# A change to a kernel

A Trainium2 kernel in raw Bass. Each change is traced through the code before it is run; then its result is given, and at the end why.

## The inputs

From the reference program:

~~~python
D_MODEL = 1024
BATCH = 1
SEQ = 512
DEPTH = 2
GRID_W = 64
CTX_LEN = 256
HEAD_DIM = 64
N_MIXERS = 4
GROUP_HEADS = D_MODEL // (N_MIXERS * HEAD_DIM)
GROUP_WIDTH = GROUP_HEADS * HEAD_DIM
KV_HEADS = GROUP_HEADS // 2
KV_WIDTH = KV_HEADS * HEAD_DIM
Q_BLOCK = 128
WINDOW = 128
ROPE_THETA = 10000.0
GLA_DK = HEAD_DIM // 2
GLA_KW = GROUP_HEADS * GLA_DK
GLA_GATE_RANK = 16
GLA_GATE_TAU = 16.0
GLA_CHUNK = 64
MLSTM_CHUNK = 64
D_FF = 4 * D_MODEL
N_MOD = 6
EPS = 1e-6
NEG = -1e30
IN_SPLITS = (GROUP_WIDTH, KV_WIDTH, KV_WIDTH,
             GROUP_WIDTH, KV_WIDTH, KV_WIDTH,
             GLA_KW, GLA_KW, GROUP_WIDTH, GROUP_WIDTH, 2 * GLA_GATE_RANK,
             GROUP_WIDTH, GROUP_WIDTH, GROUP_WIDTH, GROUP_WIDTH,
             2 * GROUP_HEADS, 2 * GROUP_HEADS)
IN_WIDTH = sum(IN_SPLITS)
kernel_name = 'hybrid_parallel_heads_dit_block'
_drawn_inputs = setup_inputs
def setup_inputs(seed: int = 0) -> dict:
    key = jax.random.key(seed)
    ks = jax.random.split(key, 24)
    f32 = jnp.float32
    nrm = lambda k, shape, s: jax.random.normal(k, shape, f32) * s
    D = D_MODEL
    return {
        'x': nrm(ks[0], (BATCH, SEQ, D), 1.0),
        'c': nrm(ks[1], (BATCH, D), 1.0),
        'ctx': nrm(ks[2], (BATCH, CTX_LEN, D), 1.0),
        'c_ctx': nrm(ks[3], (D,), 1.0),
        'w_mod': nrm(ks[4], (DEPTH, D, N_MOD * D), 0.5 * D ** -0.5),
        'b_mod': nrm(ks[5], (DEPTH, N_MOD * D), 0.02),
        'g_norm1': 1.0 + nrm(ks[6], (DEPTH, D), 0.02),
        'g_norm2': 1.0 + nrm(ks[7], (DEPTH, D), 0.02),
        'w_in': nrm(ks[8], (DEPTH, D, IN_WIDTH), D ** -0.5),
        'g_q_a': 1.0 + nrm(ks[9], (DEPTH, HEAD_DIM), 0.02),
        'g_k_a': 1.0 + nrm(ks[10], (DEPTH, HEAD_DIM), 0.02),
        'g_q_b': 1.0 + nrm(ks[11], (DEPTH, HEAD_DIM), 0.02),
        'g_k_b': 1.0 + nrm(ks[12], (DEPTH, HEAD_DIM), 0.02),
        'sink_b': nrm(ks[13], (DEPTH, GROUP_HEADS), 0.5),
        'w_gla_gate': nrm(ks[14], (DEPTH, 2, GLA_GATE_RANK, GLA_KW), GLA_GATE_RANK ** -0.5),
        'b_gla_gate': nrm(ks[15], (DEPTH, 2, GLA_KW), 0.1),
        'g_gla_out': 1.0 + nrm(ks[16], (DEPTH, HEAD_DIM), 0.02),
        'b_mlstm_i': nrm(ks[17], (DEPTH, 2, GROUP_HEADS), 0.1),
        'b_mlstm_f': 3.0 + nrm(ks[18], (DEPTH, 2, GROUP_HEADS), 0.5),
        'g_mlstm_out': 1.0 + nrm(ks[19], (DEPTH, HEAD_DIM), 0.02),
        'w_out': nrm(ks[20], (DEPTH, D, D), D ** -0.5),
        'w_mlp1': nrm(ks[21], (DEPTH, D, D_FF), D ** -0.5),
        'w_mlp2': nrm(ks[22], (DEPTH, D_FF, D), D_FF ** -0.5),
    }
def setup_inputs(seed=0):
    import zlib
    import numpy as np
    out = dict(_drawn_inputs(seed))
    spreads = {}
    factors = {'g_norm1': 6.718,
     'g_norm2': 4.381,
     'g_q_a': 8.0,
     'g_k_a': 8.0,
     'g_q_b': 8.0,
     'g_k_b': 8.0,
     'sink_b': 8.0,
     'b_gla_gate': 8.0,
     'g_gla_out': 8.0,
     'b_mlstm_i': 64.0,
     'g_mlstm_out': 64.0}
    for name, (base, spread) in spreads.items():
        noise = np.random.default_rng([zlib.crc32(name.encode()), seed]).standard_normal(out[name].shape)
        drawn = base * np.exp(spread * noise) if base else spread * noise
        out[name] = __import__('jax').numpy.asarray(drawn.astype(out[name].dtype))
    for name, factor in factors.items():
        out[name] = (out[name] * factor).astype(out[name].dtype)
    return out
~~~

## The kernel

This version passes the check below. Parts that the changes do not touch are left out, as marked.

~~~python
import numpy as np
import concourse.bass as bass
from concourse import mybir
F32 = mybir.dt.float32
F32R = mybir.dt.float32r
BF16 = mybir.dt.bfloat16
U8 = mybir.dt.uint8
ALU = mybir.AluOpType
ACT = mybir.ActivationFunctionType
AX_X = mybir.AxisListType.X
P = 128
D_MODEL = 1024
SEQ = 512
CTX = 256
T = SEQ + CTX
DEPTH = 2
GRID_W = 64
HD = 64
KD = D_MODEL // P
TILES = T // P
LAT_TILES = SEQ // P
GLA_DK = 32
GATE_RANK = 16
GLA_TAU = 16.0
# ... lines 25 to 30 left out
IN_SLOTS = 12
# ... lines 32 to 37 left out
FEATS = 13
ONE_RAW = LAYER_SLOTS + 2
G_OF = (0, 0, 1, 2, 2, 3)
GATE_SLOT = 7
Q_FEATS = (0, 1, 3, 4, 6, 8, 9)
ORDER = ((4, 5, 0, 1, 2, 3), (5, 4, 3, 2, 1, 0))
# ... lines 44 to 47 left out
C_SEL = C_SIN + SEQ
# ... lines 49 to 66 left out
    def add(self, k=1):
        self.n += k
        return self.at(0)
# ... lines 70 to 80 left out
def build(nc, x_in, ctx_in, w_big, w_mod, vecs, consts, gla_gate, rows, out):
    def place(name, off, shape, dt=F32):
        return nc.alloc_sbuf_tensor_at(name, [P] + list(shape), dt, offset=off)
    base = (nc.sbuf_base + 63) // 64 * 64
    cur = [base]
    def keep(name, shape, dt=F32):
        size = int(np.prod(shape)) * {F32: 4, F32R: 4, BF16: 2, U8: 1}[dt]
        off = cur[0]
        cur[0] += (size + 31) // 32 * 32
        return place(name, off, shape, dt)
    xT = keep("xT", [KD, T])
    raw = [keep(f"raw{r}", [KD, WC]) for r in range(2)]
    w_hi = [keep(f"w_hi{r}", [KD, WC], F32R) for r in range(2)]
    w_lo = [keep(f"w_lo{r}", [KD, WC], F32R) for r in range(2)]
    cst = keep("cst", [C_KEEP])
    ones = keep("ones", [P])
    lmask = keep("lmask", [8, P], U8)
    ident_b = keep("ident_b", [P], BF16)
    m_left = keep("m_left", [P], BF16)
    m_right = keep("m_right", [P], BF16)
    p_after = keep("p_after", [P], BF16)
    p_before = keep("p_before", [P], BF16)
    vcol = [keep("vcol0", [V_ALL]), keep("vcol1", [LV])]
    cs = keep("cs", [KD, 2])
    modt = [keep(f"modt{l}", [2 * 48]) for l in range(DEPTH)]
    gs = keep("gs", [KD, 2])
    mod_acc_at = cur[0]
# ... lines 108 to 115 left out
    es = keep("es", [2, 4])
    psum_e = keep("psum_e", [2, 4])
    rs = keep("rs", [2, 4])
    dex = keep("dex", [2, TILES])
    mp = keep("mp", [TILES])
    mend = keep("mend", [TILES])
    dec = keep("dec", [TILES])
    dcb = keep("dcb", [4, TILES])
    ms8 = keep("ms8", [TILES * 8])
    ident = cst[:, C_IDENT:C_IDENT + P]
    block = cst[:, C_BLOCK:C_BLOCK + P]
    swap = cst[:, C_SWAP:C_SWAP + P]
    cos = cst[:, C_COS:C_COS + SEQ]
    sin = cst[:, C_SIN:C_SIN + SEQ]
    sel = cst[:, C_SEL:C_SEL + 8]
    hm8 = cst[:, C_HM:C_HM + 8]
    TB = T * 4
    RH = cur[0]
    RS = RH + KD * TB
    RU = RS + KD * TB
    RV = RU + 16 * TB
# ... lines 137 to 150 left out
    tmp = [place(f"tmp{i}", RV + i * TB, [T]) for i in range(8)]
    ft = [None] * FEATS
    v_ab = place("v_ab", RU + 6 * TB, [TILES, 256])
    for i in range(6):
        ft[i] = place(f"ft{i}", RU + i * TB, [T])
    for i in range(6, FEATS):
        ft[i] = place(f"ft{i}", RU + (i + 2) * TB, [T])
    SPARE = RU + 15 * TB
    vd1 = place("vd1", RV, [TILES, 4, 65])
    sig_r = place("sig_r", RV + 6 * 260 * 4, [TILES, 256])
    vc = place("vc", RV + 6 * 260 * 4, [TILES, 256])
    ro = place("ro", RV + 6 * 516 * 4, [TILES, 512])
    yT_hi = place("yT_hi", RU, [KD, T], F32R)
    yT_lo = place("yT_lo", RU + KD * TB, [KD, T], F32R)
    hid_hi = place("hid_hi", RU, [KD, T], F32R)
    hid_lo = place("hid_lo", RU + KD * TB, [KD, T], F32R)
    gswap = place("gswap", mod_acc_at, [P])
    rab = place("rab", RS, [6, T])
    kb1 = [place(f"kb1_{m}", RS + (6 + m) * TB, [T]) for m in range(2)]
    rt = [place(f"rt{i}", RH + i * 2048, [SEQ]) for i in range(8)]
    prob = [place(f"prob{i}", RS + i * TB, [T]) for i in range(2)]
    probT = [place(f"probT{i}", RS + (2 + i) * TB, [T]) for i in range(2)]
# ... lines 173 to 179 stand in the diff
    ktc = [place(f"ktc{d}", RU + (2 + d) * TB, [T]) for d in range(2)]
    umask = place("umask", RU + 7 * TB, [2, 256])
    HT = 3 * P
    sacc = place("sacc", RU, [3, 4, P])
    eqk = [place(f"eqk{b}", RU + (2 + b) * TB, [2, HT]) for b in range(2)]
    qbd = [place(f"qbd{b}", RU + (4 + 2 * b) * TB, [3, 4, P]) for b in range(2)]
# ... lines 186 to 197 stand in the diff
    o += 2080
    t1 = place("t1", o, [2, 4, 65])
    t2 = place("t2", o + 2080, [2, 4, 65])
    hh = place("hh", o + 4160, [2, 4, 64])
    cst_d = place("cst_d", o + 6208, [2, 2, 2, 65])
    col = place("col", o + 8288, [TILES, 2, 4, 4])
# ... lines 204 to 209 stand in the diff
        return ps[:, b * 512 + a:b * 512 + a + n]
    def pair(g, a=0, n=1024):
        return bank(2 * (g % 2), a, n)
    S = {}
    def sem(name):
        if name not in S:
            S[name] = nc.alloc_semaphore(name)
        return S[name]
    def cols(j, n=1):
        return slice(j * P, (j + n) * P)
    def bc(ap, n):
        return ap.unsqueeze(2).to_broadcast([ap.shape[0], ap.shape[1], n])
# ... lines 222 to 254 left out
    def n_q(l):
        return T if l < DEPTH - 1 else SEQ
# ... lines 257 to 265 left out
    with blk:
# ... lines 267 to 341 left out
            def T_(name):
                return c.setdefault(name, Tally())
# ... lines 344 to 389 left out
        def _(act):
# ... lines 391 to 393 left out
            def T_(name):
                return c.setdefault(name, Tally())
# ... lines 396 to 417 left out
            def step(ins):
                ins.then_inc(sem("act_step"), 1)
                act.wait_ge(sem("act_step"), own.add())
# ... lines 421 to 428 left out
            def norm(l, which, n_t, x_total):
# ... lines 430 to 449 left out
                for k in range(KD):
# ... lines 451 to 458 left out
                    nc.scalar.activation(h_hi[:, k, 0:n_t], tmp[4 + k % 2][:, 0:n_t],
                                         ACT.Copy).then_inc(sem("h_hi_ready"), 1)
# ... lines 461 to 463 left out
            def in_proj(l):
                scale = {6: GLA_DK ** -0.5, 10: HD ** -0.5, 11: HD ** -0.5}
                for s in range(IN_SLOTS):
                    w = l * LAYER_SLOTS + s
                    for m in range(2):
                        g = 2 * s + m
                        if g < FEATS:
                            n = n_q(l) if g in Q_FEATS else T
                            act.wait_ge(sem("big_done"), big.add())
                            if g == 12:
                                ins = nc.scalar.activation(ft[g][:], pair(g, 0, T), ACT.Identity,
                                                           bias=lvec(l, LV_GB), scale=1.0)
                            else:
                                ins = nc.scalar.activation(ft[g][:, 0:n], pair(g, 0, n), ACT.Copy,
                                                           scale=scale.get(g, 1.0))
# ... lines 479 to 490 stand in the diff
                for i, n in enumerate(n_i):
                    nc.scalar.activation(rab[:, i, 0:n], ft[i][:, 0:n], ACT.Square).then_inc(sem("sqab_ready"), 1)
                for i, n in enumerate(n_i):
                    act.wait_ge(sem("msab_ready"), T_("msab").add())
                    nc.scalar.activation(rab[:, i, 0:n], pair(i, 0, n), ACT.Ln, bias=eps[:, 0:1],
                                         scale=1.0 / HD).then_inc(sem("lnab_done"), 1)
                for i, n in enumerate(n_i):
                    act.wait_ge(sem("lnab_done"), T_("lnab").add())
                    nc.scalar.activation(rab[:, i, 0:n], rab[:, i, 0:n], ACT.Exp,
                                         scale=-0.5).then_inc(sem("rab_ready"), 1)
            def attention(l):
# ... lines 502 to 504 left out
                def evac(u):
# ... lines 506 to 511 left out
                    nc.scalar.activation(probT[u % 2][:, 0:len(keys) * P], bank(4, 0, len(keys) * P),
                                         ACT.Copy).then_inc(sem("pt_ready"), 1)
                for u, (m, j, h) in enumerate(units):
# ... lines 515 to 519 left out
                    nc.scalar.activation(prob[u % 2][:, 0:T - lo], pair(u, lo, T - lo), ACT.Exp,
                                         bias=nb[:, jj % 2, h:h + 1], scale=HD ** -0.5,
                                         accum_out=psum_e[:, jj % 2, h:h + 1]).then_inc(sem("exp_done"), 1)
                    if m == 1 and h == 3:
                        nc.scalar.activation(es[:, jj % 2, :], se[:, jj % 2, :],
                                             ACT.Exp).then_inc(sem("es_ready"), 1)
                    if u >= 1:
                        evac(u - 1)
                evac(n - 1)
                T_("nb").add(n), T_("tr").add(n), T_("pv").add(n)
            def gla(l):
                for d in range(2):
# ... lines 532 to 538 stand in the diff
                nc.scalar.activation(ex[:], ex[:], ACT.Exp, scale=1.0 / GLA_TAU).then_inc(sem("ex_ready"), 1)
                nc.scalar.activation(dex[:], dex[:], ACT.Exp, scale=1.0 / GLA_TAU).then_inc(sem("ex_ready"), 1)
                for d in range(2):
                    act.wait_ge(sem("kt_done"), T_("kt").add())
                    nc.scalar.activation(ktc[d][:], pair(d, 0, T), ACT.Copy).then_inc(sem("ktc_ready"), 1)
                act.wait_ge(sem("kdec_ready"), T_("kdec").add(2))
                for d in range(2):
                    nc.scalar.activation(ex[:, d, :], bb[d][:], ACT.Exp,
                                         scale=1.0 / GLA_TAU).then_inc(sem("ex_ready"), 1)
                n_lev = [nt for _, nt in halves(l) for _ in range(8)]
                def level_exp(it, nt):
                    b = it % 2
                    act.wait_ge(sem("e_raw"), T_("er").add())
                    nc.scalar.activation(eqk[b][:, :, 0:nt * P], eqk[b][:, :, 0:nt * P], ACT.Exp,
                                         scale=1.0 / GLA_TAU).then_inc(sem("e_ready"), 1)
                def level_blocks(it, j0, nt):
# ... lines 555 to 559 left out
                    src = eqk[b][:, 0, 0:nt * P] if li > 0 else ft[6][:, j0 * P:(j0 + nt) * P]
# ... lines 561 to 565 left out
                for hf, (j0, nt) in enumerate(halves(l)):
# ... lines 567 to 572 left out
                        level_blocks(it, j0, nt)
                    for t in range(nt):
                        act.wait_ge(sem("oc_done"), T_("oc").add())
                        nc.scalar.activation(y[:, j0 + t, 512:768], bank(4 + (j0 + t) % 2, 0, 256),
# ... lines 577 to 597 stand in the diff
                        j = ORDER[d][s]
                        if l == DEPTH - 1 and j >= LAT_TILES:
                            continue
                        act.wait_ge(sem("mb_done"), T_("mb").add())
                        if k >= 4:
                            act.wait_ge(sem("num_done"), T_("num").n + k - 3)
                        for h in range(4):
                            ins = nc.scalar.activation(wb[s % 2][:, d, h, :], bank(d, h * P, P), ACT.Exp,
                                                       bias=col[:, j, 0, d, h:h + 1], scale=-1.0)
# ... lines 607 to 609 left out
            def finish(l):
                nj = TILES if l == 0 else LAT_TILES
                for j in range(nj):
                    nc.scalar.activation(sqy[:, j, :], y[:, j, 512:1024], ACT.Square).then_inc(sem("sqy_ready"), 1)
                act.wait_ge(sem("ms8_ready"), T_("ms8").add())
                step(nc.scalar.activation(ms8[:, 0:nj * 8], ms8[:, 0:nj * 8], ACT.Ln, bias=eps[:, 0:1],
                                          scale=1.0 / HD))
                nc.scalar.activation(ms8[:, 0:nj * 8], ms8[:, 0:nj * 8], ACT.Exp,
                                     scale=-0.5).then_inc(sem("rstd8_ready"), 1)
                for j in range(nj):
                    act.wait_ge(sem("yt_done"), T_("yt").add())
                    nc.scalar.activation(yT_hi[:, :, cols(j)], pair(j).rearrange("p (k t) -> p k t", k=KD),
                                         ACT.Copy).then_inc(sem("yt_hi"), 1)
            def mlp_quarter(l, n_t, w0, i, last):
                def hid_high(m):
                    act.wait_ge(sem("sq2_ready"), T_("sq2").add())
                    nc.scalar.activation(hid_hi[:, m, 0:n_t], tmp[2 + m % 2][:, 0:n_t],
                                         ACT.Copy).then_inc(sem("hid_hi_ready"), 1)
# ... lines 628 to 675 left out
        def _(dve):
            c = {}
            def T_(name):
                return c.setdefault(name, Tally())
            big = Tally()
            own = Tally()
            def step(ins):
                ins.then_inc(sem("dve_step"), 1)
                dve.wait_ge(sem("dve_step"), own.add())
# ... lines 685 to 743 left out
            def norm(l, which, n_t):
# ... lines 745 to 755 left out
                if l == 0 and which == 1:
                    for r in range(2):
                        dve.wait_ge(sem("mod_used"), FIRST_MODS // 2 * (r + 1))
                        v.tensor_copy(mod_rows[0:2, r * 1024:(r + 1) * 1024],
                                      ps[0:2, r * 1024:(r + 1) * 1024]).then_inc(sem("mod_rows_ready"), 1)
                    dve.wait_ge(sem("mod_cols"), 1)
                    v.tensor_tensor(modt[0][:, 0:4 * FIRST_MODS].rearrange("p (m c) -> p m c", c=2),
                                    bank(6, 0, 4 * FIRST_MODS).rearrange("p (m c) -> p m c", c=2),
                                    bc(lvec(0, LV_BMOD, 2 * FIRST_MODS), 2), ALU.add).then_inc(sem("mod_out"), 1)
# ... lines 765 to 768 left out
                def low(k):
                    dve.wait_ge(sem("h_hi_ready"), T_("hhi").add())
                    v.tensor_tensor(h_lo[:, k, 0:n_t], tmp[4 + k % 2][:, 0:n_t], h_hi[:, k, 0:n_t].bitcast(F32),
                                    ALU.subtract).then_inc(sem("h_ready"), 1)
                for k in range(KD):
                    if k >= 2:
                        dve.wait_ge(sem("h_full"), T_("hf").n + k - 1)
# ... lines 776 to 782 left out
                T_("hf").add(KD)
            def in_proj(l):
                for s in range(IN_SLOTS):
                    has_mod = mod_after(l, s) is not None
                    for m in range(2):
# ... lines 788 to 793 stand in the diff
                            gate(l, 1)
                        if g == FEATS:
                            continue
                        big.add()
                        if g < FEATS:
# ... lines 799 to 801 left out
                        src = pair(g, 0, n * 256).rearrange("p (j c) -> p j c", j=n)
# ... lines 803 to 806 left out
                        elif s == GATE_SLOT + 4:
                            dst = vd1[:, j0:j0 + n, :, 0:64]
                            src = pair(g, 0, n * 256).rearrange("p (j h c) -> p j h c", j=n, h=4)
                        else:
                            dst = ro[:, j0:j0 + n, (s - GATE_SLOT) * 256:(s - GATE_SLOT + 1) * 256]
                        v.tensor_copy(dst, src).then_inc(sem("vt_ready"), 1)
# ... lines 813 to 827 stand in the diff
            def prep_ab(l):
                v.tensor_scalar(nsink[:], rowc[:, 0:4], -1.0, None, ALU.mult)
                for m in range(2):
# ... lines 831 to 867 left out
            def attention(l):
# ... lines 869 to 871 left out
                def tile_out(jj):
# ... lines 873 to 880 left out
                    v.tensor_tensor(y[:, j, m * 256:m * 256 + 256].rearrange("p (h c) -> p h c", h=4),
                                    bank(6 + jp, 0, 256).rearrange("p (h c) -> p h c", h=4),
                                    bc(rs[:, jp, :], 64), ALU.mult).then_inc(sem("yab_ready"), 1)
# ... lines 884 to 897 left out
                        normed(l, 3 + u // 2)
                    if h == 2 and u >= 4:
                        tile_out(u // 4 - 1)
# ... lines 901 to 920 stand in the diff
                    last = v.tensor_tensor_scan(bb[1][:, cols(j)][:, ::-1], one, pre[1][:, cols(j)][:, ::-1], 0.0,
                                                ALU.mult, ALU.add)
                step(last)
                ends = [bb[0][:].rearrange("p (j t) -> p j t", t=P)[:, :, P - 1],
                        bb[1][:].rearrange("p (j t) -> p j t", t=P)[:, :, 0]]
                for d in range(2):
                    v.tensor_copy(dex[:, d, :], ends[d])
                    last = v.tensor_tensor(ex[:, d, :].rearrange("p (j t) -> p j t", t=P), bc(ends[d], P),
                                           bb[d][:].rearrange("p (j t) -> p j t", t=P), ALU.subtract)
                last.then_inc(sem("ex_raw"), 1)
                dve.wait_ge(sem("ex_ready"), T_("ex").add(2))
                for d in range(2):
                    v.tensor_tensor(kdec[d][:], kc[:], ex[:, d, :], ALU.mult).then_inc(sem("kdec_ready"), 1)
                for s in range(TILES - 1):
# ... lines 935 to 937 left out
                    for d in range(2):
                        a, b = ORDER[d][s], ORDER[d][s + 1]
                        last = v.scalar_tensor_tensor(snap[:, d, b, :], snap[:, d, a, :], dex[:, d, a:a + 1],
                                                      umask[:, d, :], ALU.mult, ALU.add)
                    last.then_inc(sem("snap_ready"), 1)
                    dve.wait_ge(sem("snap_ready"), T_("snap").add())
                dve.wait_ge(sem("ex_ready"), T_("ex").add(2))
                for d in range(2):
                    v.tensor_tensor(qe[d][:, 0:n_q(l)], qc[:, 0:n_q(l)], ex[:, d, 0:n_q(l)], ALU.mult).then_inc(sem("qe_ready"), 1)
# ... lines 947 to 952 left out
                def decayed_q(it):
                    hf, li, j0, nt = seq[it]
                    if li > 0:
                        e = eqk[it % 2][:, 0, 0:nt * P]
                        dve.wait_ge(sem("e_ready"), T_("er").add())
                        v.tensor_tensor(e, qc[:, j0 * P:(j0 + nt) * P], e, ALU.mult).then_inc(sem("lev_q"), 1)
                def merge(it):
                    hf, li, j0, nt = seq[it]
                    if li == 0 and hf == 1:
                        dve.wait_ge(sem("oc_done"), T_("oc").n + 3)
                    if it >= 1:
                        dve.wait_ge(sem("lev_merged"), T_("mm").n)
                    for t in range(nt):
                        k = T_("mm").n
                        dve.wait_ge(sem("lev_done"), T_("lev").n + T_("mm").add() - T_("mm0").n)
                        v.copy_predicated(sacc[:, t], lmask[:, li, :].unsqueeze(1).to_broadcast([P, 4, P]),
                                          bank(k % 4).rearrange("p (h t) -> p h t", h=4)).then_inc(sem("lev_merged"), 1)
# ... lines 970 to 973 left out
                        merge(it - 1)
                merge(len(seq) - 1)
                n_mm = sum(q[3] for q in seq)
# ... lines 977 to 1036 stand in the diff
                    for d in range(2):
                        j = ORDER[d][s]
                        if s < TILES - 1:
                            if s >= 1:
# ... lines 1041 to 1052 left out
                    for d in range(2):
                        j = ORDER[d][s]
                        if s < TILES - 1:
                            dve.wait_ge(sem("ud_done"), T_("ud").add())
                            for p_ in range(2):
                                last = v.scalar_tensor_tensor(
                                    cst_d[:, d, nxt, p_, :], cst_d[:, d, cur_, p_, :], dcb[:, 2 * d + p_, j:j + 1],
                                    bank(d, p_ * 65, 65), ALU.mult, ALU.add)
                            last.then_inc(sem("state_ready"), 1)
# ... lines 1062 to 1183 left out
        def _(pe):
            c = {}
            def T_(name):
                return c.setdefault(name, Tally())
# ... lines 1188 to 1238 left out
            def feature_group(g, r, m, mov, n_t, ready=None):
                spans = [(0, SEQ)] + ([(SEQ, T)] if n_t == T else [])
                for k in range(KD):
                    if ready is not None:
                        pe.wait_ge(ready[0], ready[1] + k + 1)
                    for q, (w, hl) in enumerate(passes(r)):
                        for a, b in spans:
                            ins = mm(pair(g, a, b - a), w[:, k, m * P:(m + 1) * P], mov[hl][:, k, a:b],
                                     start=(k == 0 and q == 0), stop=(k == KD - 1 and q == 2))
                ins.then_inc(sem("big_done"), 1)
            def norm_sum(n_t):
                pe.wait_ge(sem("acc_added"), T_("acc").add(KD - 1))
                ins = mm(bank(4), ones[:], tmp[2][:, 0:SEQ], start=True, stop=True)
# ... lines 1252 to 1257 stand in the diff
                    r = wts.n % 2
                    pe.wait_ge(sem("lo_ready"), wts.add())
                    for m in range(2):
                        g = 2 * s + m
                        if g == FEATS:
                            continue
                        if 2 <= g <= FEATS + 1:
                            pe.wait_ge(sem("ft_ready"), ft0 + min(g - 1, FEATS))
# ... lines 1266 to 1269 left out
                        if g == 0:
                            feature_pair(0, r, (h_hi, h_lo), n_q(l), (sem("h_ready"), h0))
                        elif g == 1:
                            continue
# ... lines 1274 to 1279 stand in the diff
                                    for q, (w, hl) in enumerate(passes(r)):
                                        ins = mm(pair(g, (j - j0) * 256, 256), (h_hi, h_lo)[hl][:, k, cols(j)],
                                                 w[:, k, :], start=(k == 0 and q == 0),
# ... lines 1283 to 1287 left out
            def prep_ab(l):
# ... lines 1289 to 1296 left out
                def turn(i):
                    pe.wait_ge(sem("gswap_ready"), T_("gsw").add())
                    mm(bank(4 + i % 4), gswap[:], ft[i][:, 0:SEQ], start=True, stop=True).then_inc(sem("rot_done"), 1)
# ... lines 1300 to 1355 left out
            def gla(l):
# ... lines 1357 to 1376 left out
                for hf, (j0, nt) in enumerate(halves(l)):
                    for li in range(8):
# ... lines 1379 to 1382 left out
                        for t in range(nt):
# ... lines 1384 to 1387 left out
                            mm(bank(k % 4), kk, qbd[b][:, t], start=True, stop=True).then_inc(sem("lev_done"), 1)
                            T_("mm").add()
                    pe.wait_ge(sem("lev_merged"), T_("mg").n + T_("mm").n - T_("mm0").n)
# ... lines 1391 to 1408 left out
            def mlstm(l):
                for a, n in ((0, 4), (4, 2)):
                    for j in range(a, a + n):
                        for p_ in range(2):
                            ins = nc.tensor.transpose(pair(a // 4, (j - a) * 256 + p_ * P, P),
# ... lines 1414 to 1435 stand in the diff
                    outs = [d for d in range(2) if not (l == DEPTH - 1 and ORDER[d][s] >= LAT_TILES)]
                    if s >= 1:
                        pe.wait_ge(sem("state_ready"), st0 + 2 * s)
                    for d in outs:
                        j = ORDER[d][s]
                        mk = (p_after, p_before)[d]
# ... lines 1442 to 1448 stand in the diff
                        for p_ in range(2):
                            ins = mm(bank(2 + d, p_ * 256, 256), ft[10 + p_][:, cols(j)],
                                     qdb[:, 2 * p_:2 * p_ + 2, cols(j)], start=True, stop=True)
                        ins.then_inc(sem("qk_done"), 1)
                    if s < TILES - 1:
                        for d in range(2):
# ... lines 1455 to 1458 left out
                            for h in range(4):
                                hf = h % 2
# ... lines 1461 to 1587 left out
    gates = -np.ones(P, dtype=np.int64)
# ... lines 1589 to 1611 left out
    col = (t % GRID_W).astype(np.float32)
# ... lines 1613 to 1665 left out
~~~

## The check

Each version is built for the chip and then run in the instruction-level simulator with its race detector on. The run must end, and the outputs must be finite and agree with the reference within bounds. A version can fail by a data race, a semaphore race, a deadlock, NaN or inf, wrong values, a read of memory that it has not written, or a refusal by the build. The simulator fills memory that was never written with NaN and refuses most reads of bytes that still belong to an earlier tile.

## Change 1, to the kernel above

~~~diff
--- before.py
+++ after.py
@@ -173,7 +173,7 @@
     bb = [place(f"bb{d}", RS + d * TB, [T]) for d in range(2)]
     snap = place("snap", RS + 2 * TB, [2, TILES, 256])
     qe = [place(f"qe{d}", RS + (6 + d) * TB, [T]) for d in range(2)]
-    ls = place("ls", RU, [3, T])
+    ls = place("ls", RU, [2, T])
     pre = [place(f"pre{d}", RU + (3 + d) * TB, [T]) for d in range(2)]
     ex = place("ex", RU + 5 * TB, [2, T])
     kdec = [place(f"kdec{d}", RU + d * TB, [T]) for d in range(2)]
@@ -186,12 +186,7 @@
     kl = [place(f"kl{b}", SPARE + b * HT * 4, [HT]) for b in range(2)]
     qdb = place("qdb", RS, [4, T])
     ktd = place("ktd", RS + 4 * TB, [TILES, 256])
-    fcum = place("fcum", RS + 6 * TB, [T])
-    mrun = place("mrun", RS + 7 * TB, [T])
-    arow = place("arow", RU, [T])
-    r1 = place("r1", RU + TB, [T])
-    r2 = place("r2", RU + 2 * TB, [T])
-    o = RU + 3 * TB
+    o = RU
     wb = [place(f"wb{b}", o + b * 4096, [2, 4, P]) for b in range(2)]
     o += 8192
     vw = place("vw", o, [2, 4, 65])
@@ -204,6 +199,9 @@
     dd = place("dd", o + 9056, [2, 4])
     rd = place("rd", o + 9088, [2, 4])
     assert o + 9120 <= RU + 10 * TB
+    lsf = place("lsf", SPARE, [T])
+    r1 = place("r1", RV, [T])
+    r2 = place("r2", RV + TB, [T])
     sqy = place("sqy", RS, [TILES, 512])
     ps = nc.alloc_psum_tensor("ps", [P, 4096], F32)
     def bank(b, a=0, n=512):
@@ -479,12 +477,24 @@
                             ins.then_inc(sem("ft_ready"), 1)
                         elif g > FEATS:
                             big.add()
+                    if s == GATE_SLOT:
+                        act.wait_ge(sem("absf_ready"), l + 1)
+                        step(nc.scalar.activation(lsf[64:128, :], lsf[64:128, :], ACT.Exp))
+                        nc.scalar.activation(lsf[64:128, :], lsf[64:128, :], ACT.Ln,
+                                             bias=1.0).then_inc(sem("softplusf_ready"), 1)
+                    if s == GATE_SLOT + 3:
+                        act.wait_ge(sem("r_raw"), l + 1)
+                        nc.scalar.activation(r1[64:128, :], r1[64:128, :], ACT.Exp).then_inc(sem("r_ready"), 1)
+                        nc.scalar.activation(r2[:], r2[:], ACT.Exp).then_inc(sem("r_ready"), 1)
+                        nc.scalar.activation(dec[:], dec[:], ACT.Exp).then_inc(sem("r_ready"), 1)
                     if s in (GATE_SLOT + 1, GATE_SLOT + 2):
                         which, nj = s - GATE_SLOT - 1, n_q(l) // P
                         src = ro[:, 0:nj, which * 256:(which + 1) * 256]
                         act.wait_ge(sem("vt_ready"), 10 * l + 2 * (which + 1))
-                        nc.scalar.activation((sig_r[:, 0:nj, :], src)[which], src, ACT.Exp,
-                                             scale=-1.0).then_inc(sem("gate_exp"), 1)
+                        e = (sig_r[:, 0:nj, :], src)[which]
+                        step(nc.scalar.activation(e, src, ACT.Exp, scale=-1.0))
+                        step(nc.scalar.activation(e, e, ACT.Ln, bias=1.0))
+                        nc.scalar.activation(e, e, ACT.Exp, scale=-1.0).then_inc(sem("sigmoid_ready"), 1)
                     split_hi(w + 2)
             def prep_ab(l):
                 n_i = [n_q(l) if i in Q_FEATS else T for i in range(6)]
@@ -532,7 +542,7 @@
                     act.wait_ge(sem("pre_done"), T_("pre").add())
                     nc.scalar.activation(pre[d][:], pair(d, 0, T), ACT.Identity, bias=lvec(l, LV_BG + d),
                                          scale=1.0).then_inc(sem("pre_ready"), 1)
-                act.wait_ge(sem("abs_ready"), T_("abs").add(3))
+                act.wait_ge(sem("abs_ready"), T_("abs").add(2))
                 step(nc.scalar.activation(ls[:], ls[:], ACT.Exp))
                 nc.scalar.activation(ls[:], ls[:], ACT.Ln, bias=1.0).then_inc(sem("softplus_ready"), 1)
                 act.wait_ge(sem("ex_raw"), T_("exr").add())
@@ -577,21 +587,15 @@
                                              ACT.Copy).then_inc(sem("yc_ready"), 1)
                 T_("lev").add(sum(n_lev))
             def mlstm(l):
-                act.wait_ge(sem("qdb_zero"), T_("qz").add())
+                for a, n in ((0, 4), (4, 2)):
+                    act.wait_ge(sem("kd_done"), T_("kd").add())
+                    nc.scalar.activation(ktd[:, a:a + n, :], pair(a // 4, 0, n * 256).rearrange(
+                        "p (j c) -> p j c", j=n), ACT.Copy).then_inc(sem("ktd_ready"), 1)
                 for p_ in range(2):
                     for hf in range(2):
                         rr = slice(64 * hf, 64 * hf + 64)
                         nc.scalar.activation(qdb[rr, 2 * p_ + hf, 0:n_q(l)], ft[8 + p_][rr, 0:n_q(l)],
                                              ACT.Copy).then_inc(sem("qdb_ready"), 1)
-                for a, n in ((0, 4), (4, 2)):
-                    act.wait_ge(sem("kd_done"), T_("kd").add())
-                    nc.scalar.activation(ktd[:, a:a + n, :], pair(a // 4, 0, n * 256).rearrange(
-                        "p (j c) -> p j c", j=n), ACT.Copy).then_inc(sem("ktd_ready"), 1)
-                act.wait_ge(sem("r_raw"), T_("rr").add())
-                nc.scalar.activation(r1[64:128, :], r1[64:128, :], ACT.Exp).then_inc(sem("r_ready"), 1)
-                nc.scalar.activation(r2[:], r2[:], ACT.Exp).then_inc(sem("r_ready"), 1)
-                nc.scalar.activation(dec[:], dec[:], ACT.Exp).then_inc(sem("r_ready"), 1)
-                act.wait_ge(sem("col_ready"), T_("col").add())
                 k = 0
                 for s in range(TILES):
                     for d in range(2):
@@ -788,6 +792,8 @@
                         g = 2 * s + m
                         if has_mod:
                             mod_sum(m)
+                        if m == 0 and s >= GATE_SLOT:
+                            mlstm_gates(l, s - GATE_SLOT)
                         if m == 0 and s == GATE_SLOT + 1:
                             gate(l, 0)
                         if m == 0 and s == GATE_SLOT + 2:
@@ -813,15 +819,73 @@
                     if has_mod:
                         mod_out(0, mod_after(l, s))
                 v.memset(vd1[:, :, :, 64:65], 1.0)
+            def mlstm_gates(l, part):
+                gates = ft[12]
+                R, F = slice(0, 36), slice(64, 100)
+                def tt(ap):
+                    return ap.rearrange("p (j t) -> p j t", t=P)
+                if part == 0:
+                    dve.wait_ge(sem("ft_ready"), FEATS * (l + 1))
+                    f = gates[64:128, :]
+                    v.scalar_tensor_tensor(lsf[64:128, :], f, -1.0, f, ALU.mult, ALU.min).then_inc(sem("absf_ready"), 1)
+                    v.memset(r1[:], 0.0)
+                    v.memset(r2[:], 0.0)
+                    v.memset(mp[:], 0.0)
+                    v.memset(mend[:], 0.0)
+                    step(v.memset(dec[:], 0.0))
+                elif part == 1:
+                    dve.wait_ge(sem("softplusf_ready"), l + 1)
+                    f = gates[64:128, :]
+                    step(v.scalar_tensor_tensor(f, f, 0.0, lsf[64:128, :], ALU.min, ALU.subtract))
+                    one = ones[64:68, 0:1].to_broadcast([4, P])
+                    one1 = ones[96:100, 0:1].to_broadcast([4, P])
+                    for j in range(TILES):
+                        f0, f1 = gates[64:68, cols(j)], gates[96:100, cols(j)][:, ::-1]
+                        v.tensor_tensor_scan(f0, one, f0, 0.0, ALU.mult, ALU.add)
+                        last = v.tensor_tensor_scan(f1, one1, f1, 0.0, ALU.mult, ALU.add)
+                    step(last)
+                elif part in (2, 3):
+                    if part == 2:
+                        step(v.tensor_tensor(r1[R, :], gates[R, :], gates[F, :], ALU.subtract))
+                    for s in range(TILES // 2 * (part - 2), TILES // 2 * (part - 1)):
+                        for d in range(2):
+                            j = ORDER[d][s]
+                            r = slice(32 * d, 32 * d + 4)
+                            a_, m_ = r1[r, cols(j)], gates[r, cols(j)]
+                            if d == 1:
+                                a_, m_ = a_[:, ::-1], m_[:, ::-1]
+                            last = v.tensor_tensor_scan(m_, a_, a_, mp[r, j:j + 1], ALU.max, ALU.max)
+                        step(last)
+                        if s < TILES - 1:
+                            for d in range(2):
+                                j, jn = ORDER[d][s], ORDER[d][s + 1]
+                                r = slice(32 * d, 32 * d + 4)
+                                f = slice(64 + 32 * d, 68 + 32 * d)
+                                e = j * P + (P - 1 if d == 0 else 0)
+                                last = v.tensor_tensor(mp[r, jn:jn + 1], gates[f, e:e + 1], gates[r, e:e + 1], ALU.add)
+                            step(last)
+                if part == 3:
+                    v.tensor_copy(mend[0:4, :], tt(gates[0:4, :])[:, :, P - 1])
+                    step(v.tensor_copy(mend[32:36, :], tt(gates[32:36, :])[:, :, 0]))
+                    v.tensor_tensor(tt(r1[64:100, :]), tt(r1[R, :]), bc(mend[R, :], P), ALU.subtract)
+                    v.tensor_tensor(tt(r2[R, :]), bc(mp[R, :], P), tt(gates[R, :]), ALU.subtract)
+                    v.scalar_tensor_tensor(r2[64:100, :], gates[F, :], -1.0, gates[R, :], ALU.mult, ALU.subtract)
+                    v.tensor_tensor(dec[R, :], mp[R, :], mend[R, :], ALU.subtract).then_inc(sem("r_raw"), 1)
+                elif part == 4:
+                    for q in range(2):
+                        dve.wait_ge(sem("r_trans"), T_("rtr").add())
+                        v.tensor_copy(col[:, :, q, :, :], bank(4, 0, T).rearrange(
+                            "p (j a b) -> p j a b", j=TILES, a=4)[:, :, :, 0:4]).then_inc(sem("col_ready"), 1)
+                    dve.wait_ge(sem("dec_done"), T_("decd").add())
+                    v.tensor_copy(dcb[:], bank(7, 0, 24).rearrange("p (a j) -> p a j",
+                                                                   a=4)).then_inc(sem("dcb_ready"), 1)
             def gate(l, which):
                 nj = n_q(l) // P
                 half = ro[:, 0:nj, which * 256:(which + 1) * 256]
                 e = (sig_r[:, 0:nj, :], half)[which]
                 gain = rowc[:, 4 + 256 * which:260 + 256 * which].unsqueeze(1).to_broadcast([P, nj, 256])
                 dve.wait_ge(sem("lay_landed"), 32 * (l + 1))
-                dve.wait_ge(sem("gate_exp"), T_("gexp").add())
-                step(v.tensor_scalar(e, e, 1.0, None, ALU.add))
-                step(v.reciprocal(e, e))
+                dve.wait_ge(sem("sigmoid_ready"), T_("sig").add())
                 if which == 0:
                     step(v.tensor_tensor(half, half, e, ALU.mult))
                 v.tensor_tensor(half, half, gain, ALU.mult).then_inc(sem("gate_ready"), 1)
@@ -901,20 +965,16 @@
                 tile_out(len(units) // 4 - 1)
                 T_("sc").add(len(units)), T_("pv").add(len(units)), T_("exp").add(len(units))
             def gla(l):
-                qc, kc, gates = ft[6], ft[7], ft[12]
+                qc, kc = ft[6], ft[7]
                 for d in range(2):
                     dve.wait_ge(sem("pre_ready"), T_("pre").add())
                     v.scalar_tensor_tensor(ls[:, d, :], pre[d][:], -1.0, pre[d][:], ALU.mult,
                                            ALU.min).then_inc(sem("abs_ready"), 1)
-                v.scalar_tensor_tensor(ls[:, 2, :], gates[:], -1.0, gates[:], ALU.mult,
-                                       ALU.min).then_inc(sem("abs_ready"), 1)
                 v.memset(snap[:, 0, ORDER[0][0], :], 0.0)
                 v.memset(snap[:, 1, ORDER[1][0], :], 0.0)
                 dve.wait_ge(sem("softplus_ready"), T_("sp").add())
                 for d in range(2):
                     step(v.scalar_tensor_tensor(pre[d][:], pre[d][:], 0.0, ls[:, d, :], ALU.min, ALU.subtract))
-                step(v.scalar_tensor_tensor(gates[64:128, :], gates[64:128, :], 0.0, ls[64:128, 2, :],
-                                            ALU.min, ALU.subtract))
                 one = ones[:, 0:1].to_broadcast([P, P])
                 for j in range(TILES):
                     v.tensor_tensor_scan(bb[0][:, cols(j)], one, pre[0][:, cols(j)], 0.0, ALU.mult, ALU.add)
@@ -977,60 +1037,11 @@
                 T_("lev").add(n_mm)
                 T_("oc").add(sum(nt for _, nt in halves(l)))
             def mlstm(l):
-                gates = ft[12]
-                v.memset(qdb[:], 0.0).then_inc(sem("qdb_zero"), 1)
-                v.memset(cst_d[:], 0.0)
-                v.memset(mrun[:], 0.0)
-                v.memset(r1[:], 0.0)
-                v.memset(r2[:], 0.0)
-                v.memset(mp[:], 0.0)
-                v.memset(mend[:], 0.0)
-                v.memset(dec[:], 0.0)
-                step(v.memset(fcum[:], 0.0))
-                one = ones[64:68, 0:1].to_broadcast([4, P])
-                one1 = ones[96:100, 0:1].to_broadcast([4, P])
-                for j in range(TILES):
-                    v.tensor_tensor_scan(fcum[0:4, cols(j)], one, gates[64:68, cols(j)], 0.0, ALU.mult, ALU.add)
-                    last = v.tensor_tensor_scan(fcum[32:36, cols(j)][:, ::-1], one1, gates[96:100, cols(j)][:, ::-1],
-                                                0.0, ALU.mult, ALU.add)
-                step(last)
-                R = slice(0, 36)
-                step(v.tensor_tensor(arow[R, :], gates[R, :], fcum[R, :], ALU.subtract))
-                for s in range(TILES):
-                    for d in range(2):
-                        j = ORDER[d][s]
-                        r = slice(32 * d, 32 * d + 4)
-                        a_, m_ = arow[r, cols(j)], mrun[r, cols(j)]
-                        if d == 1:
-                            a_, m_ = a_[:, ::-1], m_[:, ::-1]
-                        last = v.tensor_tensor_scan(m_, a_, a_, mp[r, j:j + 1], ALU.max, ALU.max)
-                    step(last)
-                    if s < TILES - 1:
-                        for d in range(2):
-                            j, jn = ORDER[d][s], ORDER[d][s + 1]
-                            r = slice(32 * d, 32 * d + 4)
-                            e = j * P + (P - 1 if d == 0 else 0)
-                            last = v.tensor_tensor(mp[r, jn:jn + 1], fcum[r, e:e + 1], mrun[r, e:e + 1], ALU.add)
-                        step(last)
-                mr = mrun[:].rearrange("p (j t) -> p j t", t=P)
-                v.tensor_copy(mend[0:4, :], mr[0:4, :, P - 1])
-                step(v.tensor_copy(mend[32:36, :], mr[32:36, :, 0]))
-                def tt(ap):
-                    return ap.rearrange("p (j t) -> p j t", t=P)
-                v.tensor_copy(r1[R, :], arow[R, :])
-                v.tensor_tensor(tt(r1[64:100, :]), tt(arow[R, :]), bc(mend[R, :], P), ALU.subtract)
-                v.tensor_tensor(tt(r2[R, :]), bc(mp[R, :], P), tt(mrun[R, :]), ALU.subtract)
-                v.scalar_tensor_tensor(r2[64:100, :], fcum[R, :], -1.0, mrun[R, :], ALU.mult, ALU.subtract)
-                v.tensor_tensor(dec[R, :], mp[R, :], mend[R, :], ALU.subtract).then_inc(sem("r_raw"), 1)
-                for q in range(2):
-                    dve.wait_ge(sem("r_trans"), T_("rtr").add())
-                    last = v.tensor_copy(col[:, :, q, :, :], pair(q, 0, T).rearrange(
-                        "p (j a b) -> p j a b", j=TILES, a=4)[:, :, :, 0:4])
-                last.then_inc(sem("col_ready"), 1)
-                dve.wait_ge(sem("dec_done"), T_("decd").add())
-                v.tensor_copy(dcb[:], bank(4, 0, 24).rearrange("p (a j) -> p a j", a=4)).then_inc(sem("dcb_ready"), 1)
-                dve.wait_ge(sem("dcb_ready"), T_("dcb").add())
-                dve.wait_ge(sem("col_ready"), T_("col").add())
+                for h in range(4):
+                    a = 64 - 64 * (h % 2)
+                    v.memset(qdb[a:a + 64, h, 0:n_q(l)], 0.0)
+                v.memset(cst_d[:], 0.0).then_inc(sem("qdb_zero"), 1)
+                dve.wait_ge(sem("qdb_zero"), l + 1)
                 seen = set()
                 for s in range(TILES):
                     cur_, nxt = s % 2, (s + 1) % 2
@@ -1252,6 +1263,23 @@
                 if n_t == T:
                     ins = mm(bank(5, 0, CTX), ones[:], tmp[2][:, SEQ:T], start=True, stop=True)
                 ins.then_inc(sem("ms_ready"), 1)
+            def gate_columns(q):
+                if q == 0:
+                    pe.wait_ge(sem("r_ready"), T_("r").add(3))
+                else:
+                    pe.wait_ge(sem("col_ready"), T_("r").n // 3 * 2 - 1)
+                for j in range(TILES):
+                    ins = nc.tensor.transpose(bank(4, j * P, P), (r1, r2)[q][:, cols(j)], ident)
+                ins.then_inc(sem("r_trans"), 1)
+                if q == 1:
+                    for d in range(2):
+                        for p_ in range(2):
+                            for hf in range(2):
+                                h = 4 * d + 2 * p_ + hf
+                                a = 7 * 512 + (2 * d + p_) * TILES
+                                ins = mm(ps[64 * hf:64 * hf + 64, a:a + TILES], sel[:, h:h + 1].to_broadcast([P, 64]),
+                                         dec[:], start=True, stop=True)
+                    ins.then_inc(sem("dec_done"), 1)
             def in_proj(l):
                 ft0, vt0, h0 = T_("ft").n, T_("vt").n, T_("h").n
                 for s in range(IN_SLOTS):
@@ -1274,6 +1302,8 @@
                         elif g < FEATS:
                             feature_group(g, r, m, (h_hi, h_lo), n_q(l) if g in Q_FEATS else T)
                         else:
+                            if s == IN_SLOTS - 1:
+                                gate_columns(m)
                             j0, n = token_tiles(l, s, m)
                             for j in range(j0, j0 + n):
                                 for k in range(KD):
@@ -1414,22 +1444,8 @@
                                                       ft[10 + p_][:, cols(j)], ident)
                     ins.then_inc(sem("kd_done"), 1)
                 pe.wait_ge(sem("ktd_ready"), T_("ktd").add(2))
-                pe.wait_ge(sem("r_ready"), T_("r").add(3))
-                for q in range(2):
-                    for j in range(TILES):
-                        ins = nc.tensor.transpose(pair(q, j * P, P), (r1, r2)[q][:, cols(j)], ident)
-                    ins.then_inc(sem("r_trans"), 1)
-                for d in range(2):
-                    for p_ in range(2):
-                        for hf in range(2):
-                            h = 4 * d + 2 * p_ + hf
-                            a = 4 * 512 + (2 * d + p_) * TILES
-                            ins = mm(ps[64 * hf:64 * hf + 64, a:a + TILES], sel[:, h:h + 1].to_broadcast([P, 64]),
-                                     dec[:], start=True, stop=True)
-                ins.then_inc(sem("dec_done"), 1)
                 pe.wait_ge(sem("qdb_ready"), T_("qdb").add(4))
-                pe.wait_ge(sem("col_ready"), T_("col").add())
-                pe.wait_ge(sem("dcb_ready"), T_("dcb").add())
+                pe.wait_ge(sem("qdb_zero"), l + 1)
                 st0 = T_("st").n
                 for s in range(TILES):
                     cur_ = s % 2
@@ -1442,7 +1458,7 @@
                         mm(bank(d), ident_b[:], mk[:].unsqueeze(1).to_broadcast([P, 4, P]), start=True, stop=False)
                         for h in range(4):
                             ins = mm(bank(d, h * P, P), sel[:, 4 * d + h:4 * d + h + 1].to_broadcast([P, P]),
-                                     mrun[:, cols(j)], start=False, stop=(h == 3))
+                                     ft[12][:, cols(j)], start=False, stop=(h == 3))
                         ins.then_inc(sem("mb_done"), 1)
                         if T_("pk").n >= 1:
                             pe.wait_ge(sem("p_ready"), T_("pr").n)
~~~

### Trace

1. The diff, hunk by hunk.
 - Buffers: `ls` shrinks to [2, T].
 - `fcum`, `mrun`, `arow` and the old `r1`, `r2` go. `o` moves from RU + 3·TB to RU, which shifts `wb`, `vw`, `t1`, `t2`, `hh`, `cst_d`, `col`, `dd`, `rd`.
 - `lsf` at SPARE, `r1` at RV, `r2` at RV + TB.
 - ACT `in_proj`: Exp/Ln on `lsf` at slot 7, three Exps with `r_ready` at slot 10, sigmoid in three ACT steps with `sigmoid_ready`.
 - ACT `gla`: `abs_ready` count 3 becomes 2.
 - ACT `mlstm`: `ktd` before `qdb`; the waits on `qdb_zero`, `r_raw`, `col_ready` are dropped.
 - DVE: `mlstm_gates` in five parts, working in place in ft[12]; `gate` waits `sigmoid_ready`; `gla` loses the third row; `mlstm` zeroes only the complementary quarters of `qdb`.
 - PE: `gate_columns(q)` at slot 11 in banks 4, 5 and 7; `mlstm` waits `qdb_zero`; the mb matmul reads ft[12].

2. `ls` and `abs_ready`. DVE now raises `abs_ready` twice per layer and ACT adds 2. `pre` still starts at RU + 3·TB, above the 2·TB of `ls`. The counts agree.

3. Forget-gate handshake. At slot 7 DVE waits `ft_ready` ≥ 13(l+1), writes `lsf[64:128]` and raises `absf_ready`. ACT waits l+1, steps its Exp, then its Ln raises `softplusf_ready`. DVE part 1 at slot 8 waits l+1. `lsf` takes SPARE, 3072 bytes, and ft[12] ends exactly at RU + 15·TB. No cycle here. The inputs `f` and `lsf[64:128]` both start at partition 64, so they match.

4. Sigmoid. ACT waits `vt_ready`, then Exp(-x), Ln(1+e), Exp(-ln) gives 1/(1+e^-x). The dependent operations are separated by `step`. One increment per gate meets `T_("sig").add()`: 1, 2 in layer 0 and 3, 4 in layer 1. Sound.

5. Part 1 scans. `one = ones[64:68, ...]` with `gates[64:68, ...]`, and `one1 = ones[96:100, ...]` with `gates[96:100, ...]`. Each pair starts on one partition. The running sum is now left in place at partitions 64 and 96, where the old version put it in `fcum[0:4]` and `fcum[32:36]`. Who consumes it, and from which partitions?

6. Part 2 begins `v.tensor_tensor(r1[R, :], gates[R, :], gates[F, :], ALU.subtract)` with `R, F = slice(0, 36), slice(64, 100)`. Both inputs are SBUF tensors in ft[12]: in0 starts at partition 0 and in1 at partition 64. The removed line was `tensor_tensor(arow[R, :], gates[R, :], fcum[R, :], ...)`, both at 0. The Trainium skill's page "VectorE: DVE Perf Modes" states that the compiler back end compares the start partitions of the SBUF inputs of `tensor_tensor`, `scalar_tensor_tensor` and the scan, and refuses the instruction with NCC_IBIR297 when they differ. Here 0 ≠ 64, with no PSUM operand to exempt it.

7. Other places of the same kind. The carry `v.tensor_tensor(mp[r, jn:jn + 1], gates[f, e:e + 1], gates[r, e:e + 1], ALU.add)` has starts 64 and 0 for d=0, and 96 and 32 for d=1; it is emitted for s = 0..4 in each layer. Part 3's `scalar_tensor_tensor(r2[64:100, :], gates[F, :], -1.0, gates[R, :], ...)` has 64 against 0. By contrast `tt(r1[64:100])` from `r1[R]` and `mend[R]` has both inputs at 0 and only its output elsewhere, which is not compared. The first group therefore meets the build rule on every schedule.

8. `r1`, `r2` against `vd1`. `vd1` covers RV..RV+6240 and `r1`, `r2` cover RV..RV+6144. Can the slot 11 copy into `vd1` overtake the PE transposes? DVE part 4 precedes that copy and waits `r_trans` for both q. PE's q=1 waits `col_ready` ≥ 1 (layer 0: 3//3·2−1 = 1; layer 1: 6//3·2−1 = 3), which DVE raises after its first copy. Ordered, and no deadlock, since DVE does not need group 22 before part 4. How modulation work uses banks 4 to 7 stands in left-out lines.

9. Placement of `col` with `o = RU`. After `wb` and `vw`, o = RU + 8192 + 2080 = RU + 10272, and `col` is at +8288, so RU + 18560 to RU + 19328. `v_ab` is at RU + 6·TB = RU + 18432, for 6144 bytes. Part 4 writes `col` in slot 11, the `vd1` slot, while slots 7 and 8 take the `ro` branch; the `v_ab` write falls in left-out branches of earlier slots. So `col` overwrites tile 0 of `v_ab`, columns 32 to 223, before attention.

10. Does `col` survive to `mlstm`? `ex` covers RU + 15360 to RU + 21504, and `qbd1` covers RU + 18432 to RU + 24576. Both are written in `gla`, between the `col` copy and ACT's `bias=col[:, j, 0, d, h:h + 1]`. Nothing rewrites `col` in `mlstm`, so the biases there are leftovers from `gla`. A built version would give wrong numbers.

11. `qdb`. For h=0 DVE zeroes partitions 64..127 and ACT fills 0..63; for h=1 the reverse. The bytes are disjoint, and PE waits both `qdb_ready` and `qdb_zero`. This closes. `dcb` and `cst_d` are written by DVE ahead of the `qdb_zero` wait on the same queue.

12. Ranking. The mismatched start partitions of `gates[R]` and `gates[F]` are met when the kernel is built, before any instruction runs. The misplaced `col` would surface only in the values. The forecast is a refusal by the build, with wrong values as what would remain if that operand rule were not applied.

Verdict before the run: the build refuses it (chance of passing: 3 in 100).

### Result

The version read memory that it had not written, or went out of bounds.

~~~text
RuntimeError: Attempt to read data for sbuf tensor v_ab_118 (id: 75) accessed memory that's potentially conflicting with
  - col_186 (line 83, 
~~~

## Trying a fix

Step 9 found this fault: the refused read is of `v_ab_118`, and `col_186`, at RU + 18560 to RU + 19328, is the later tile on its bytes; the message is cut after line 83. `col` needs bytes of its own until `mlstm` ends, which also answers step 10.

~~~diff
--- before.py
+++ after.py
@@ -122,4 +122,5 @@
     dec = keep("dec", [TILES])
     dcb = keep("dcb", [4, TILES])
+    col = keep("col", [TILES, 2, 4, 4])
     ms8 = keep("ms8", [TILES * 8])
     ident = cst[:, C_IDENT:C_IDENT + P]
@@ -196,5 +197,4 @@
     hh = place("hh", o + 4160, [2, 4, 64])
     cst_d = place("cst_d", o + 6208, [2, 2, 2, 65])
-    col = place("col", o + 8288, [TILES, 2, 4, 4])
     dd = place("dd", o + 9056, [2, 4])
     rd = place("rd", o + 9088, [2, 4])
~~~

A kept `col` shares no byte with `v_ab`, `ex` or `qbd`, so attention reads its values and the ACT biases survive `gla`. The cost is 768 more bytes per partition, and the total stands partly in left-out lines, so running out of space is the main risk. A race or a wrong value later in `mlstm` may also have been hidden. The unequal start partitions of steps 6 and 7 did not stop this run before its simulated reads. Passing is somewhat more likely than not. Chance of passing: 60 in 100.

The patched version was refused by the build.

~~~text
AssertionError: (229888, 229368)
  line 1679, in kernel: build(nc, *args, out)
  line 139, in build: assert END <= nc.sbuf_usable_end, (END, nc.sbuf_usable_end)
~~~

### A second try, on top of the first

The first fault was rightly named, but its patch fell short: the kept `col` takes 768 bytes and raises `END` to 229888, 520 above `nc.sbuf_usable_end`, 229368. Only 248 bytes were free before. So here the values are to share space. `lsf` is dead after slot 8, and `kl` takes SPARE only in the levels of `gla`; attention has no printed use of it. In `gla`, columns 768 to 1023 of each tile of `y` likely wait for `mlstm`. `col` at its changed address is free once the levels are merged. This repair carries the values along these three places, ordered before the readers. Part 4 can write SPARE, `gla` can move them to `y`, and `mlstm` can fill `col` before `qdb_zero`, which PE awaits before the first `mb_done`.

~~~diff
--- before.py
+++ after.py
@@ -122,5 +122,4 @@
     dec = keep("dec", [TILES])
     dcb = keep("dcb", [4, TILES])
-    col = keep("col", [TILES, 2, 4, 4])
     ms8 = keep("ms8", [TILES * 8])
     ident = cst[:, C_IDENT:C_IDENT + P]
@@ -197,4 +196,6 @@
     hh = place("hh", o + 4160, [2, 4, 64])
     cst_d = place("cst_d", o + 6208, [2, 2, 2, 65])
+    col = place("col", o + 8288, [TILES, 2, 4, 4])
+    col_park = place("col_park", SPARE, [TILES, 2, 4, 4])
     dd = place("dd", o + 9056, [2, 4])
     rd = place("rd", o + 9088, [2, 4])
@@ -875,5 +876,5 @@
                     for q in range(2):
                         dve.wait_ge(sem("r_trans"), T_("rtr").add())
-                        v.tensor_copy(col[:, :, q, :, :], bank(4, 0, T).rearrange(
+                        v.tensor_copy(col_park[:, :, q, :, :], bank(4, 0, T).rearrange(
                             "p (j a b) -> p j a b", j=TILES, a=4)[:, :, :, 0:4]).then_inc(sem("col_ready"), 1)
                     dve.wait_ge(sem("dec_done"), T_("decd").add())
@@ -971,4 +972,5 @@
                     v.scalar_tensor_tensor(ls[:, d, :], pre[d][:], -1.0, pre[d][:], ALU.mult,
                                            ALU.min).then_inc(sem("abs_ready"), 1)
+                v.tensor_copy(y[:, :, 768:800], col_park[:].rearrange("p j q a b -> p j (q a b)"))
                 v.memset(snap[:, 0, ORDER[0][0], :], 0.0)
                 v.memset(snap[:, 1, ORDER[1][0], :], 0.0)
@@ -1041,4 +1043,5 @@
                     a = 64 - 64 * (h % 2)
                     v.memset(qdb[a:a + 64, h, 0:n_q(l)], 0.0)
+                v.tensor_copy(col[:].rearrange("p j q a b -> p j (q a b)"), y[:, :, 768:800])
                 v.memset(cst_d[:], 0.0).then_inc(sem("qdb_zero"), 1)
                 dve.wait_ge(sem("qdb_zero"), l + 1)
~~~

`END` returns to its earlier value, `v_ab` keeps its bytes through attention, and the values skip the writes of `ex`, `qbd` and `kl`. Steps between the copies order them on DVE, and `qdb_zero` covers the last one. The risks are a hidden use of SPARE or of the last columns of `y`, a writer of `kl` that does not wait for DVE, and an unrelated race in the reordered `mlstm`. These leave passing about even. Chance of passing: 56 in 100.

The patched version passed the check.

The run confirms that `v_ab` keeps its bytes and that `END` fits again. The patch cures the fault and keeps the whole change, at the price of two more DVE copies and use of SPARE and 32 columns of each tile of `y`. That those columns are free, and that `kl` takes SPARE only in the levels, was guessed at left-out lines. The pass bears it out for the simulator alone; the patched version was not run on a chip.

## Why change 1 failed

The deciding rule is the check's: most reads of bytes that still belong to another tile are refused. The refused read is likely attention's, after part 4 of `mlstm_gates` has written `col` in input slot 11. In the original, `o` was RU + 9216, which put `col` at RU + 27776, clear of `v_ab`, and it was written only in `mlstm`.

By the code's addresses a chip would be harmed too (not run): the values of `v_ab` really are overwritten.

The trace in hindsight. Step 9 computed the overlap correctly, and step 10 found the later loss of `col`. Step 10's last sentence, "A built version would give wrong numbers", was false as a forecast, because the run stopped at the read of `v_ab`. Step 12 repeated the error: "The misplaced `col` would surface only in the values." The check states that it refuses most reads of bytes belonging to an earlier tile, and the read of `v_ab` was refused, before any comparison of outputs.

Steps 6 and 7 took NCC_IBIR297, which the skill's VectorE page ascribes to the compiler back end, as something this check applies to `gates[R, :]` against `gates[F, :]`, and step 12 ranked it first. Step 7's "The first group therefore meets the build rule on every schedule", step 12's forecast of a refusal by the build and the verdict were therefore false for this check. The run got past the build, and the patched version keeps those operands and passes, so this check did not apply the refusal that the page describes. The printed check did not name that verifier. The same page's hang condition also needs an exposed later instruction, which no step tested; the simulator pass does not settle it (not run on a chip).

To carry over. When a change moves a placed buffer's base and also moves its first write earlier, list every buffer on those bytes that is live from the new write to the last read. An overlap found that way loses values, and under a check that refuses most reads of another tile's bytes it most often shows as a refused read.
